# A change to a kernel

A Trainium2 kernel in raw Bass. Each change is traced through the code before it is run; then its result is given, and at the end why.

## The inputs

From the reference program:

~~~python
D_MODEL = 1024
BATCH = 1
SEQ = 256
DEPTH = 2
D_MIX = D_MODEL
HG_HEADS = 4
HG_WIDTH = D_MIX // 4
HG_HEAD_DIM = HG_WIDTH // HG_HEADS
HG_KEY_DIM = 64
HG_CHUNK = 16
LRU_WIDTH = D_MIX // 4
LRU_BLOCKS = 4
LRU_BLOCK_DIM = LRU_WIDTH // LRU_BLOCKS
CONV_WIDTH = 4
LRU_C = 8.0
DA_WIDTH = D_MIX - HG_WIDTH - LRU_WIDTH
DA_HEADS = 4
DA_HEAD_DIM = DA_WIDTH // (2 * DA_HEADS)
Q_BLOCK = 128
D_FF = 3584
N_EXPERTS = 8
TOP_K = 2
N_DENSE = (DEPTH + 1) // 2
N_MOE = DEPTH // 2
DN_ALPHA = (2.0 * DEPTH) ** 0.25
DN_BETA = (8.0 * DEPTH) ** -0.25
EPS = 1e-5
PROJ_SIZES = (HG_HEADS * HG_KEY_DIM, HG_HEADS * HG_KEY_DIM, HG_WIDTH, HG_WIDTH,
              LRU_WIDTH, LRU_WIDTH, DA_WIDTH, DA_WIDTH, DA_WIDTH)
PROJ_SPLITS = tuple(sum(PROJ_SIZES[:i + 1]) for i in range(len(PROJ_SIZES) - 1))
D_PROJ = sum(PROJ_SIZES)
kernel_name = 'hybrid_hgrn2_rglru_diffattn_moe_deepnorm'
~~~

The reference program's inputs, by name, type and shape:

~~~text
x: float32 [1, 256, 1024]
w_in: float32 [2, 1024, 3072]
w_out: float32 [2, 1024, 1024]
hg_lb_logits: float32 [2, 256]
hg_norm_g: float32 [2, 256]
lru_conv_w: float32 [2, 4, 256]
lru_conv_b: float32 [2, 256]
lru_wa: float32 [2, 4, 64, 64]
lru_ba: float32 [2, 256]
lru_wx: float32 [2, 4, 64, 64]
lru_bx: float32 [2, 256]
lru_lambda: float32 [2, 256]
da_lq1: float32 [2, 64]
da_lk1: float32 [2, 64]
da_lq2: float32 [2, 64]
da_lk2: float32 [2, 64]
da_norm_g: float32 [2, 512]
ln1_g: float32 [2, 1024]
ln1_b: float32 [2, 1024]
ln2_g: float32 [2, 1024]
ln2_b: float32 [2, 1024]
ffn_wg: float32 [1, 1024, 3584]
ffn_wu: float32 [1, 1024, 3584]
ffn_wd: float32 [1, 3584, 1024]
router_w: float32 [1, 1024, 8]
moe_wg: float32 [1, 8, 1024, 3584]
moe_wu: float32 [1, 8, 1024, 3584]
moe_wd: float32 [1, 8, 3584, 1024]
~~~

## The kernel

This version passes the check below. Parts that the changes do not touch are left out, as marked.

~~~python
import math
from contextlib import ExitStack
import concourse.bass as bass
from concourse import mybir
P = 128
SLOT_RAW = 3
SLOT_SPLIT = 3
AHEAD = 3
PIECE = 2048
FAR = -3.0e38
def decoder_trunk(nc, x, w_in, w_out, hg_lb_logits, hg_norm_g, lru_conv_w, lru_conv_b, lru_wa, lru_ba,
                  lru_wx, lru_bx, lru_lambda, da_lq1, da_lk1, da_lq2, da_lk2, da_norm_g,
                  ln1_g, ln1_b, ln2_g, ln2_b, ffn_wg, ffn_wu, ffn_wd, router_w, moe_wg, moe_wu, moe_wd, out):
# ... lines 14 to 16 left out
    _, SEQ, D = x.shape
    DEPTH = w_in.shape[0]
    TB = SEQ // P
    DC = D // P
    NCOL = w_in.shape[2] // 256
    F = ffn_wg.shape[2]
    FB = F // 512
# ... lines 24 to 33 left out
    assert (SEQ, D, DEPTH, NCOL, FB * 512, E) == (256, 1024, 2, 12, 3584, 8)
# ... lines 35 to 38 left out
    N_MIX = NCOL + len(OUT_ORDER)
    N_FFN = 6 * FB
    MIX0 = [l * (N_MIX + N_FFN) for l in range(DEPTH)]
    DENSE0 = MIX0[0] + N_MIX
    MOE0 = MIX0[1] + N_MIX
    NB = FB // 2 + 1
    ITEM0 = MOE0 + 12
    SEAM0 = ITEM0 + N_FFN - 14
    RING, ONCE, FIRST = 14, 7, 2
    assert N_FFN % RING == 0 and N_FFN % SLOT_SPLIT == 0
    TURN = N_FFN // FB
    assert TURN % SLOT_RAW == 0 and TURN % SLOT_SPLIT == 0
    C_LB, C_HGN, C_CW, C_CB, C_BA, C_BX, C_LAM, C_DAN, N_VEC = 0, 4, 8, 24, 28, 32, 36, 40, 48
    ctx = ExitStack()
    with ctx:
        def sb(name, shape, dt=f32, where=ctx):
            return where.enter_context(nc.sbuf_tensor(name, shape, dt))
# ... lines 56 to 62 stand in the diff
        mixT_hi = sb("mixT_hi", [P, DC * SEQ], f32r)
        with ExitStack() as places:
            once_t = [sb(f"once{k}", [P, PIECE], f32, places) for k in range(SLOT_SPLIT + 2)]
        w_hi = [sb(f"w_hi{k}", [P, PIECE], f32r) for k in range(SLOT_SPLIT)]
        mixT_lo = sb("mixT_lo", [P, DC * SEQ], f32r)
        actT_lo = sb("actT_lo", [P, DC * SEQ], f32r)
        raw = ring_t[0:SLOT_RAW]
        norm_gb = sb("norm_gb", [P, 2, D])
        xres = sb("xres", [P, TB, D])
        ident = sb("ident", [P, P])
        ident_alpha = sb("ident_alpha", [P, P])
        iota_row = sb("iota_row", [P, P])
        before = sb("before", [P, P], bf16)
# ... lines 76 to 85 left out
        with ExitStack() as places:
            gate_a = sb("gate_a", [P, DEPTH, 2, P], f32, places)
            gate_x = sb("gate_x", [P, DEPTH, 2, P], f32, places)
# ... lines 89 to 105 left out
        with ExitStack() as mixer_only:
# ... lines 107 to 138 left out
            dv = [run[n][:, :].rearrange("p (t n) -> p t n", t=TB) for n in (2, 1)]
            prob1 = shared[:, :, :].rearrange("p a n -> p (a n)").rearrange(
                "p (m h k) -> p m h k", m=2, h=DA_HEADS)
            prob0 = sides_t[:, :, :].rearrange("p m (h k) -> p m h k", h=DA_HEADS)
            hsq, hout = rel
# ... lines 144 to 150 stand in the diff
        once_more.append(sb("once_more1", [P, PIECE]))
        hid_sig = sb("hid_sig", [P, 1024])
        hid1 = sb("hid1", [P, 512])
        picked_next = sb("picked_next", [P, SEQ + 1])
        logit = sb("logit", [P, TB, E])
# ... lines 156 to 181 left out
        with ExitStack() as places:
            first_t = [sb(f"first{k}", [P, PIECE], f32, places) for k in range(FIRST)]
        with ExitStack() as places:
            sb("w_hi_above", [P, PIECE], f32, places)
            mix_hi = w_hi + [sb("w_hi3", [P, PIECE], f32r, places)]
        xg_tok = sb("xg_tok", [P, D])
        hid = sb("hid0", [P, 1024])
        keep += [sb(f"keep{n}", [P, 2 * SEQ], bf16) for n in (1, 2)]
        vec_rows = sb("vec_rows", [N_VEC, P])
        sb("first_end", [P, PIECE - 5 * P])
        hid2 = [hid[:, 0:512], hid1[:, :]]
# ... lines 193 to 201 left out
        sel_tmp = sel_area[:, 4 * COLS * E:8 * COLS * E].rearrange("p (k t c e) -> p k t c e", k=2, t=TB, c=COLS)
        above = sel_area[:, 8 * COLS * E:8 * COLS * E + E * E].rearrange("p (a b) -> p a b", a=E)
        def last_bank(t, h):
            return bank[3 if t + h == 0 else 4 + 2 * t + h]
        bank = [ctx.enter_context(nc.psum_tensor(f"bank{k}", [P, 512], f32)) for k in range(8)]
# ... lines 207 to 212 stand in the diff
        x_in = [sem(f"x_in{t}") for t in range(TB)]
        vec_in, gate_in, lam_in, norm_in, rw_in, stored = [
            sem(n) for n in "vec_in gate_in lam_in norm_in rw_in stored".split()]
        consts, consts2, lam_taken, vecT_done, vec_done, lam_exp, lam_done, lamB_done, lx_blank = [
            sem(n) for n in "consts consts2 lam_taken vecT_done vec_done lam_exp lam_done lamB_done lx_blank".split()]
        sums_done, x_ready, xT_done, xT_hi_ready, xT_lo_ready, norm_used = [
            sem(n) for n in "sums_done x_ready xT_done xT_hi_ready xT_lo_ready norm_used".split()]
        taken, f_ready, logf_done, qk_ready, rel_done, exp_done, side_done, level_done, level_taken = [
            sem(n) for n in ("taken f_ready logf_done qk_ready rel_done exp_done side_done "
                             "level_done level_taken").split()]
        xc_ready, gates_done, act_lru, tanh_done, root_in, root_done, gelu_in, gelu_sig, lru_out, lru_hi = [
            sem(n) for n in ("xc_ready gates_done act_lru tanh_done root_in root_done gelu_in gelu_sig "
                             "lru_out lru_hi").split()]
        score_done, score_taken, max_done, prob_done, ratio_done, w_done, wT_done, wT_taken = [
            sem(n) for n in "score_done score_taken max_done prob_done ratio_done w_done wT_done wT_taken".split()]
        hpv_done, hsq_done, hms_done, hstd_done, hgate_done, hout_done, hT_done, hT_hi_ready, mix_lo = [
            sem(n) for n in "hpv_done hsq_done hms_done hstd_done hgate_done hout_done hT_done hT_hi_ready mix_lo".split()]
        dpv_done, dsq_done, dms_done, dstd_done, dout_done, dT_done, dT_hi_ready = [
            sem(n) for n in "dpv_done dsq_done dms_done dstd_done dout_done dT_done dT_hi_ready".split()]
        soft_ready, decay_done, var_done, ln_std = [sem(n) for n in "soft_ready decay_done var_done ln_std".split()]
        d_silu, d_h, d_hi, d_lo = [sem(n) for n in "d_silu d_h d_hi d_lo".split()]
        x_whole, x_whole_end, logit_done, gap_done, gap_exp, m_gate = [
            sem(n) for n in "x_whole x_whole_end logit_done gap_done gap_exp m_gate".split()]
        routed_done, rank_done, items_done, xs_done, xs_free = [
            sem(n) for n in "routed_done rank_done items_done xs_done xs_free".split()]
        m_pick, m_pickT, m_pick_out, m_slot, m_gath, m_xg_tok, m_xgT, m_xg_hi, m_xg_lo, m_back, m_acc = [
            sem(n) for n in ("m_pick m_pickT m_pick_out m_slot m_gath m_xg_tok m_xgT m_xg_hi m_xg_lo "
                             "m_back m_acc").split()]
        m_silu, m_h, m_T, m_T_hi, m_T_lo, m_y_full, m_y_half = [
            sem(n) for n in "m_silu m_h m_T m_T_hi m_T_lo m_y_full m_y_half".split()]
        dve_step, act_step, pool_step = sem("dve_step"), sem("act_step"), sem("pool_step")
        def ring(c, turns=0):
            return c % SLOT_RAW, c % SLOT_SPLIT, 16 * (c // SLOT_RAW + 1) + 16 * (TURN // SLOT_RAW) * turns, c + TURN * turns
        actT = [t[:, :].rearrange("p (c t) -> p c t", c=DC) for t in (actT_hi, actT_lo)]
        xg_hi, xg_lo = actT_lo[:, 0:DC * P], actT_lo[:, DC * P:2 * DC * P]
# ... lines 248 to 261 stand in the diff
            k = c - MOE0 - FIRST - RING
            return k if isinstance(i, int) and i == 0 and 0 <= k < ONCE else None
        def first_of(c, i):
            return c - MOE0 if isinstance(i, int) and i == 0 and c - MOE0 < FIRST else None
        def early(c, i):
# ... lines 267 to 276 stand in the diff
            return SEAM0 + p if p < 8 else SEAM0 + p + 2 if p < 12 else SEAM0 + p - 32 if p >= 40 else ITEM0 + p - 12
        def lin(p):
            return at(p) - N_FFN if p < 12 else at(p)
        mixT = [t[:, :].rearrange("p (c t) -> p c t", c=DC) for t in (mixT_hi, mixT_lo)]
        x_whole_t = ring_t[SLOT_RAW + AHEAD + SLOT_SPLIT][:, :].rearrange("p (c t) -> p c t", c=DC)
# ... lines 282 to 284 left out
            return actT[k][:, 4 * (q % 2):4 * (q % 2) + 4, q // 2 * P:(q // 2 + 1) * P]
        def round_heads(r):
            return (1, (2 * r, 2 * r + 1)) if r < 2 else (0, tuple(range(DA_HEADS)))
        in_v = w_in.rearrange("l (c p) (b n) -> l b p c n", p=P, n=256)
        out_v = w_out.rearrange("l (q c p) n -> l q p c n", p=P, c=2)
# ... lines 290 to 302 stand in the diff
            def load(c, src, turns=0, reuse=True):
                slot, _, _, n = ring(c, turns)
                if reuse:
                    sp.wait_ge(lo_ready, n - SLOT_RAW + 1)
                dst = raw[slot][:, :].rearrange("p (c n) -> p c n", c=src.shape[1])
                sp.dma_start(dst, src).then_inc(full[slot], 16)
            def load_router():
                sp.dma_start(rw[:, :, :], router_w[0].rearrange("(c p) e -> p c e", p=P)).then_inc(rw_in, 16)
            def load_mixer(l):
                for j in range(NCOL):
                    if l == 0 and j == 0:
                        for t in range(TB):
                            sp.dma_start(xres[:, t, :], x[0, t * P:(t + 1) * P, :]).then_inc(x_in[t], 16)
                        for h in range(2):
                            dst = raw[0][:, h * 1024:(h + 1) * 1024].rearrange("p (c n) -> p c n", c=4)
                            sp.dma_start(dst, in_v[0, ORDER[0], :, 4 * h:4 * h + 4, :]).then_inc(full[0] if h else first_in, 16)
                        for k, v in enumerate((da_lq1, da_lk1, da_lq2, da_lk2)):
                            sp.dma_start(lam_rows[:, k, :], v.rearrange("(a l) d -> a (l d)", a=1)).then_inc(lam_in, 16)
                        continue
                    load(MIX0[l] + j, in_v[l, ORDER[j]], reuse=MIX0[l] + j >= SLOT_RAW)
                    if l and j in FIRST_AT:
                        load_first(FIRST_AT[j])
                for j, q in enumerate(OUT_ORDER):
                    load(MIX0[l] + NCOL + j, out_v[l, q])
# ... lines 327 to 333 stand in the diff
                    sp.wait_ge(used, c - RING - ONCE + 1)
                elif k >= RING:
                    where, landed = once_w[once_of(c, i)], got_once[once_of(c, i)]
                    if k == RING:
                        sp.wait_ge(used, MIX0[1] + NCOL)
                    elif k == RING + SLOT_SPLIT + 2:
                        sp.wait_ge(mix_lo, 4 * DEPTH)
                    elif k == RING + SLOT_SPLIT + 3:
                        sp.wait_ge(dpv_done, DEPTH)
                    else:
                        sp.wait_ge(used, MOE0 + min(k - RING - 3, 0))
                elif k < 0:
                    where, landed = first_t[first_of(c, i)][:, :], got_first[first_of(c, i)]
# ... lines 347 to 365 stand in the diff
                        load_piece(c + q, i, moe_up_v[m][e, :, 2 * q:2 * q + 2, 1024 * b:1024 * b + 1024], first=first)
                else:
# ... lines 368 to 375 stand in the diff
                elif k < ITEM0 + 4 - MOE0:
                    load_up(ITEM0, 1, 0, 1, 0, True, (k % 4,))
                elif k < ITEM0 + 8 - MOE0:
                    load_down(ITEM0 + 4, 0, 0, 0, True, (k % 4,))
                else:
# ... lines 381 to 385 left out
            def load_rest(e, i, last, first=False):
                load_up(ITEM0 + 8, 0, e, 2, i, first, (3,) if first else range(4))
                load_up(ITEM0 + 12, 1, e, 2, i, first)
                load_down(ITEM0 + 16, e, 1, i, first)
                load_up(ITEM0 + 20, 0, e, 3, i, first)
                load_up(ITEM0 + 22, 1, e, 3, i, first)
                load_down(ITEM0 + 24, e, 2, i, first)
# ... lines 393 to 401 left out
            with sp.Fori(0, FB) as fb:
                for h in range(2):
                    for m in range(2):
                        load(DENSE0 + 2 * h + m, up_v[m][2 * fb + h], fb)
                for h in range(2):
# ... lines 407 to 413 stand in the diff
            n_first = sp.value_load(item_i[0:1, 0:1], min_val=1, max_val=1 + OVER)
            def expert(col):
                return sp.value_load(item_i[0:1, bass.ds(col + 1, 1)], min_val=0, max_val=E - 1)
            def next_item(col, next_col, i, last=False):
                e = expert(col)
# ... lines 419 to 421 left out
            with sp.Fori(0, n_first) as i:
# ... lines 423 to 429 left out
            for q in range(2 * TB):
                sp.wait_ge(x_ready, 2 * TB * (2 * DEPTH - 1) + q + 1)
                cols = slice(q % 2 * 512, (q % 2 + 1) * 512)
                sp.dma_start(out[0, q // 2 * P:(q // 2 + 1) * P, cols], xres[:, q // 2, cols]).then_inc(stored, 16)
            sp.wait_ge(stored, 16 * 2 * TB)
        @block.gpsimd
        def _(pool):
# ... lines 437 to 445 left out
            step(pool.memset(ident[:, :], 0.0))
            pool.affine_select(out=ident[:, :], in_=ident[:, :], pattern=[[-1, P]], compare_op=ALU.not_equal,
                               fill=1.0, base=0, channel_multiplier=1).then_inc(consts, 1)
            def load_gates():
                for g, t in ((lru_wa, gate_a), (lru_wx, gate_x)):
                    step(pool.memset(t[:, :, :, :], 0.0))
                    view = g.rearrange("l (c h) i j -> h i (l c) j", h=2)
                    for h in range(2):
                        rows = slice(64 * h, 64 * h + 64)
# ... lines 455 to 461 left out
            for n in range(2 * DEPTH):
# ... lines 463 to 469 left out
                step(pool.tensor_scalar(ident_alpha[:, :], ident[:, :], ALPHA, None, ALU.mult))
# ... lines 471 to 514 left out
        def _(pe):
            def product(o, a, b, first, last):
                pe.matmul(o, a[0], b[0], start=first, stop=False, skip_group_check=True)
                pe.matmul(o, a[1], b[0], start=False, stop=False, skip_group_check=True)
                return pe.matmul(o, a[0], b[1], start=False, stop=last, skip_group_check=True)
            def piece(c, width, turns=0):
                _, k, _, n = ring(c, turns)
                pe.wait_ge(lo_ready, n + 1)
                return [t[:, :].rearrange("p (c n) -> p c n", n=width) for t in (w_hi[k], w_lo[k])]
# ... lines 524 to 531 left out
            def add_residual(first, t, h, start=False):
                pe.matmul(bank[first + 2 * t + h][:, :], ident_alpha[:, :], xres[:, t, h * 512:(h + 1) * 512],
                          start=start, stop=False, skip_group_check=True)
            def transpose_x(n):
                for q in range(2 * TB):
# ... lines 537 to 549 left out
                    for c in range(4):
                        last = pe.transpose(bank[q][:, c * P:(c + 1) * P],
                                            xres[:, t, (4 * h + c) * P:(4 * h + c + 1) * P], ident[:, :])
# ... lines 553 to 570 left out
            def route_x():
                def turn(q):
                    pe.wait_ge(x_ready, 2 * TB * (2 * DEPTH - 2) + q + 1)
                    for c in range(4):
                        last = pe.transpose(bank[q][:, c * P:(c + 1) * P],
                                            xres[:, q // 2, (4 * (q % 2) + c) * P:(4 * (q % 2) + c + 1) * P], ident[:, :])
# ... lines 577 to 595 left out
            def first_projection():
                w = [t[:, :].rearrange("p (c n) -> p c n", n=256) for t in (w_hi[0], w_lo[0])]
                for g in range(2):
                    o, s = bank[0][:, g * 256:(g + 1) * 256], slice(g * P, (g + 1) * P)
# ... lines 600 to 611 left out
                    for c in range(DC):
                        if g == 0 and c % 4 == 0:
                            pe.wait_ge(lo_ready if c else first_lo, 1)
                        last = pe.matmul(o, w[1][:, c, s], actT[0][:, c, :], start=False, stop=c == DC - 1,
                                         skip_group_check=True)
                last.then_inc(used, 1)
            def second_projection():
                pe.wait_ge(hi_ready, 2)
                w = [t[:, :].rearrange("p (c n) -> p c n", n=256) for t in (w_hi[1], w_lo[1])]
                for g in range(2):
                    o, s = bank[1][:, g * 256:(g + 1) * 256], slice(g * P, (g + 1) * P)
# ... lines 623 to 626 left out
                    if g == 0:
                        pe.wait_ge(lo_ready, 2)
# ... lines 629 to 631 left out
                last.then_inc(used, 1)
            def project(l, j):
# ... lines 634 to 655 left out
                last.then_inc(used, 1)
            def level(l, m):
# ... lines 658 to 665 left out
                for c in range(2):
                    if m == HG_LEVELS - 1:
                        for h in range(2):
                            r = slice(64 * h, 64 * h + 64)
# ... lines 670 to 672 left out
                    for t in range(TB):
                        q = 2 * t + c
                        s = slice(c * SEQ + t * P, c * SEQ + (t + 1) * P)
                        for h in range(2):
                            r = slice(64 * h, 64 * h + 64)
# ... lines 678 to 693 left out
            def scores(l, r):
# ... lines 695 to 699 left out
                for h in range(2 if r < 2 else DA_HEADS):
                    for m in range(2):
                        rows = slice(64 * m, 64 * m + 64)
# ... lines 703 to 717 left out
            def out_project(l, j, between=None):
# ... lines 719 to 726 left out
                last.then_inc(used, 1)
            def out_project_attention(l):
                for t in range(TB):
                    for h in range(2):
                        for j in (2, 3):
# ... lines 732 to 736 left out
                            if t and h:
                                last.then_inc(used, 1)
# ... lines 739 to 751 left out
            def transpose_weights(k, w):
                for h in range(DA_HEADS):
                    last = pe.transpose(bank[k][:, h * P:(h + 1) * P], w[:, h, :], ident[:, :])
# ... lines 755 to 757 left out
            for l in range(DEPTH):
                transpose_x(2 * l)
                if l == 0:
                    pe.wait_ge(vec_in, 16 * 8)
                    pe.transpose(bank[7][:, 0:N_VEC], vec_rows[:, :], ident[0:N_VEC, 0:N_VEC]).then_inc(vecT_done, 1)
# ... lines 763 to 788 left out
                for c in range(2):
                    for t in range(TB):
                        last = pe.transpose(bank[4][:, c * SEQ + t * P:c * SEQ + (t + 1) * P],
                                            hout[:, :].rearrange("p (t n) -> p t n", t=TB)[:, t, c * P:(c + 1) * P],
                                            ident[:, :])
# ... lines 794 to 810 left out
                for h in range(DA_HEADS):
                    for t in range(TB):
                        last = pe.transpose(bank[4 + h // 2][:, (h % 2) * SEQ + t * P:(h % 2) * SEQ + (t + 1) * P],
                                            dout[:, t, h * P:(h + 1) * P], ident[:, :])
# ... lines 815 to 823 left out
                def gate_up(fb):
                    for k in range(4):
# ... lines 826 to 835 left out
                        last.then_inc(used, 1)
# ... lines 837 to 841 left out
                with pe.Fori(0, FB - 1) as fb:
                    gate_up(fb)
                    for h in range(2):
# ... lines 845 to 849 left out
                        last.then_inc(used, 1)
                gate_up(FB - 1)
                ws = []
                for h in range(2):
                    ws.append(piece(DENSE0 + 4 + h, D, FB - 1))
                    pe.wait_ge(d_lo, 2 * (FB - 1) + h + 1)
# ... lines 856 to 859 left out
                for n in range(2):
                    for h in range(2):
                        last = down_part(ws[h], h, 1, n)
                        if n:
                            last.then_inc(used, 1)
# ... lines 865 to 875 left out
            def split_piece(f, p, width):
                pe.wait_ge(lo_ready, split_count(f, p))
                return [t.rearrange("p (c n) -> p c n", n=width)
                        for t in (hi_of(f, p)[:, :], ring_lo[slot_of(at(p))])]
            def whole_piece(c, width, i):
                k = first_of(c, i)
                if k is not None:
                    pe.wait_ge(got_first[k], 16)
                    return first_t[k][:, :].rearrange("p (c n) -> p c n", n=width)
                k = once_of(c, i)
# ... lines 886 to 892 stand in the diff
                    w = split_piece(f, p + q, 1024 if wide else 512)
                    for k in range(2 if wide else 4):
                        c = 2 * q + k if wide else 4 * q + k
                        for n in range(2 if wide else 1):
                            last = product(bank[m + n][:, :], [a[:, c, :] for a in xg],
                                           [t[:, k, 512 * n:512 * n + 512] for t in w], c == 0, c == DC - 1)
                    last.then_inc(used, 1)
            def up_half(c0, m, i, wide=True):
                width = 512 if wide else 256
                for q in range(4 if wide else 2):
                    w = whole_piece(c0 + q, 2 * width, i)
                    for k in range(2 if wide else 4):
                        c = 2 * q + k if wide else 4 * q + k
                        for r in range(2):
                            last = pe.matmul(bank[m][HALF * r:HALF * r + HALF, 0:width],
                                             xh[:, c % 4, HALF * (c // 4):HALF * (c // 4) + HALF],
                                             w[:, k, width * r:width * r + width], start=c == 0, stop=c == DC - 1,
                                             skip_group_check=True, tile_position=(0, HALF * r))
                    last.then_inc(used, 1)
# ... lines 912 to 923 stand in the diff
                for d in pieces:
                    w = split_piece(f, p + d, D)
                    for k in range(2):
                        for m in range(2):
                            last = product(bank[4 + m][:, :], [t[:, 2 * d + k, :] for t in hT],
                                           [t[:, k, m * 512:(m + 1) * 512] for t in w],
                                           first and d + k == 0, False)
                    last.then_inc(used, 1)
            def down_half(c, n, i, wide=True, first=False, pieces=range(4), hTh=hTh):
                pe.wait_ge(m_T_lo, n)
                for d in pieces if wide else range(2):
                    w = whole_piece(c + d, D, i)
                    r, j = (d // 2, d % 2) if wide else (d, 0)
                    for k in range(2):
                        for m in range(2):
                            last = pe.matmul(bank[4][HALF * m:HALF * m + HALF, :],
                                             hTh[:, 2 * j + k, HALF * r:HALF * r + HALF],
                                             w[:, k, m * 512:(m + 1) * 512],
                                             start=first and d + k == 0, stop=False, skip_group_check=True,
                                             tile_position=(0, HALF * m))
                    last.then_inc(used, 1)
            def take_pick(n):
                pe.wait_ge(m_gate, n)
                for t in range(TB):
                    pe.transpose(bank[3][:, t * P:(t + 1) * P], pick[:, t, :], ident[:, :])
# ... lines 949 to 969 left out
            def transpose_gathered_full(n):
                pe.wait_ge(m_xg_tok, n)
                for c in range(DC):
                    last = pe.transpose(bank[6 + c // 4][:, c % 4 * P:(c % 4 + 1) * P],
                                        xg_tok[:, c * P:(c + 1) * P], ident[:, :])
                last.then_inc(m_xgT, 1)
            def transpose_gathered_half(n, rows=xg_tok):
                pe.wait_ge(m_xg_tok, n)
                for c in range(4):
                    last = pe.transpose(bank[7][:, c * P:(c + 1) * P], rows[:, c * P:(c + 1) * P], ident[:, :])
# ... lines 980 to 986 left out
            def scatter_half(g):
                pe.wait_ge(m_y_half, g + 1)
                for t in range(TB):
                    for h in range(2):
                        rows = slice(HALF * h, HALF * h + HALF)
                        pe.matmul(bank[4 + 2 * t + h][:, :], pickT[rows, t * P:(t + 1) * P],
                                  y_tok[rows, 0:512], start=True, stop=True).then_inc(m_back, 1)
            def full_item(i, f):
                n = NB * i
                pe.wait_ge(m_h, n + 1)
                up_full(f, 12, 2, pieces=(0, 1))
                pe.wait_ge(m_acc, 4 * i + 4)
                turn_full(n + 1)
                up_full(f, 12, 2, pieces=(2, 3))
                down_full(f, 16, n + 1, first=True)
# ... lines 1002 to 1015 left out
            def half_first(i):
                n = NB * i
# ... lines 1018 to 1020 left out
                down_half(ITEM0 + 4, n + 1, i, first=True)
# ... lines 1022 to 1026 left out
            def half_last(i, gather, transpose_gathered):
                n = NB * i
# ... lines 1029 to 1035 left out
            def last_half(i, g):
                n = NB * i
                half_first(i)
                for t in range(TB):
                    for h in range(2):
                        pe.matmul(last_bank(t, h)[:, :], ident[:, :], xres[:, t, h * 512:(h + 1) * 512],
# ... lines 1042 to 1046 left out
                down_half(ITEM0 + 24, n + 3, i, pieces=(0, 1))
                turn_half(n + 4, False)
                down_half(ITEM0 + 24, n + 3, i, pieces=(2,))
                down_half(ITEM0 + 24, n + 3, i, pieces=(3,))
                down_half(SEAM0, n + 4, i, False, hTh=hT_last)
                pe.wait_ge(m_y_half, g + 1)
                for t in range(TB):
                    for h in range(2):
                        rows = slice(HALF * h, HALF * h + HALF)
# ... lines 1056 to 1060 left out
            def seam_full_half(i, f):
                n = NB * i
# ... lines 1063 to 1071 left out
            def seam_half_full(i, g, f_next):
                n = NB * i
# ... lines 1074 to 1084 left out
            def seam_half_half(i, g):
                n = NB * i
# ... lines 1087 to 1099 left out
            up_half(MOE0, 0, 0)
            up_half(MOE0 + 4, 1, 0)
            pe.wait_ge(m_silu, 1)
            up_half(MOE0 + 8, 0, 0)
# ... lines 1104 to 1124 left out
        def _(act):
# ... lines 1126 to 1130 left out
            def hi(c, turns=0):
                slot, k, landed, n = ring(c, turns)
                act.wait_ge(full[slot], landed)
                if c >= SLOT_SPLIT:
                    act.wait_ge(used, n - SLOT_SPLIT + 1)
                act.activation(w_hi[k][:, :], raw[slot][:, :], ACT.Copy).then_inc(hi_ready, 1)
            def first_part(h):
                s = slice(h * 1024, (h + 1) * 1024)
                act.wait_ge(full[0] if h else first_in, 16)
                act.activation(w_hi[0][:, s], raw[0][:, s], ACT.Copy).then_inc(hi_ready if h else first_hi, 1)
# ... lines 1141 to 1147 left out
            def xT_hi(n, parts=range(2 * TB)):
                for q in parts:
# ... lines 1150 to 1172 left out
            def recurrent_gates(l):
                act.wait_ge(gates_done, l + 1)
                for c in range(2):
                    s = slice(c * SEQ, (c + 1) * SEQ)
# ... lines 1177 to 1185 left out
                for c in range(2):
                    s = slice(c * SEQ, (c + 1) * SEQ)
# ... lines 1188 to 1197 left out
            for l in range(DEPTH):
# ... lines 1199 to 1210 left out
                for j in range(NCOL):
# ... lines 1212 to 1214 left out
                    act.wait_ge(used, MIX0[l] + j + 1)
# ... lines 1216 to 1221 left out
                    elif kind == HF:
                        act.activation(logf[:, :], b[:, :], ACT.Sigmoid)
                        done = act.activation(hk[:, :], b[:, :], ACT.Sigmoid, scale=-1.0)
                    elif kind == HI:
                        done = act.activation(hv[:, :, :], b3, ACT.Copy)
                    elif kind == HG:
                        act.activation(hgate, b3, ACT.Copy)
                        done = act.activation(hgate_sig, b3, ACT.Sigmoid)
                    elif kind == LX:
# ... lines 1231 to 1233 left out
                    elif kind == LG:
# ... lines 1235 to 1238 left out
                    elif kind in (DQ, DQ + 1):
                        h = 2 * (kind - DQ)
                        done = act.activation(dq[:, h:h + 2, :], b3, ACT.Copy)
                    elif kind in (DK, DK + 1):
# ... lines 1243 to 1258 left out
                    if j == 8:
                        act.wait_ge(lru_out, l + 1)
                        act.activation(mixT_hi[:, 2 * SEQ:4 * SEQ], lr[:, :], ACT.Copy).then_inc(lru_hi, 1)
# ... lines 1262 to 1275 left out
                for c in range(2):
                    last = act.activation(mixT_hi[:, c * SEQ:(c + 1) * SEQ], bank[4][:, c * SEQ:(c + 1) * SEQ],
# ... lines 1278 to 1290 left out
                for h in range(DA_HEADS):
                    last = act.activation(mixT_hi[:, (4 + h) * SEQ:(5 + h) * SEQ],
# ... lines 1293 to 1309 left out
                def hidden(fb, h):
                    act.wait_ge(used, DENSE0 + 2 * h + 2 + TURN * fb)
                    act.activation(hid_sig[:, 0:512], bank[2 * h][:, :], ACT.Silu).then_inc(d_silu, 1)
                    act.wait_ge(d_h, 2 * fb + h + 1)
                    act.activation(mixT_hi[:, h * 512:(h + 1) * 512], hid2[h], ACT.Copy).then_inc(d_hi, 1)
# ... lines 1315 to 1321 left out
                with act.Fori(0, FB - 1) as fb:
                    blocks(fb)
                    hi(DENSE0 + 7, fb)
                blocks(FB - 1)
                norm_std(1, 0)
                hi(DENSE0 + 7, FB - 1)
# ... lines 1328 to 1330 left out
            act.wait_ge(x_ready, 2 * TB * (2 * DEPTH - 1))
            for t in range(TB):
                act.activation(xs[:, t, :], xres[:, t, :], ACT.Copy).then_inc(xs_done, 1)
            act.wait_ge(gap_done, 1)
            act.activation(gates[:, 0, :], gates[:, 3, :], ACT.Exp).then_inc(gap_exp, 1)
# ... lines 1336 to 1342 stand in the diff
                act.wait_ge(used, done)
                act.wait_ge(m_h, n - 1)
                for k in range(2 if wide else 1):
                    last = act.activation(hid_sig[:, k * 512:(k + 1) * 512], bank[k][:, :], ACT.Silu)
                last.then_inc(m_silu, 1)
            def silu_half(n, done, wide=True, first=False):
                act.wait_ge(used, done)
                if not first:
                    act.wait_ge(m_h, n - 1)
                width = 512 if wide else 256
                act.activation(hid_sig[:, 0:width], bank[0][:, 0:width], ACT.Silu).then_inc(m_silu, 1)
            def turned_full(n, wide=True):
                act.wait_ge(m_T, n)
                for k in range(2 if wide else 1):
# ... lines 1357 to 1377 left out
            def output_full(n, done):
                act.wait_ge(used, done)
# ... lines 1380 to 1383 left out
            def output_half(n, done):
                act.wait_ge(used, done)
                act.wait_ge(m_slot, n)
                act.activation(y_tok[:, 0:512], bank[4][:, :], ACT.Copy, scale=gate_slot[:, :]).then_inc(m_y_half, 1)
            def full_item(i, f):
                n, c = NB * i, N_FFN * i
# ... lines 1390 to 1410 left out
            def half_first(i):
                n, c = NB * i, N_FFN * i
                silu_half(n + 2, SILU_AT[1] + c)
                silu_half(n + 3, SILU_AT[2] + c)
            def half_last(i, rows=None):
                n, c = NB * i, N_FFN * i
# ... lines 1417 to 1426 left out
            def seam_full_half(i, f):
                n, c = NB * i, N_FFN * i
# ... lines 1429 to 1434 left out
            def seam_half_full(i, f_next):
                n, c = NB * i, N_FFN * i
# ... lines 1437 to 1445 left out
            def seam_half_half(i):
                n, c = NB * i, N_FFN * i
# ... lines 1448 to 1453 left out
            silu_half(1, MOE0 + 4, first=True)
# ... lines 1455 to 1476 left out
            act.wait_ge(used, SEAM0 + 2 + N_FFN * i)
# ... lines 1478 to 1482 left out
        def _(dve):
# ... lines 1484 to 1488 left out
            def lo(c, turns=0):
                slot, k, _, n = ring(c, turns)
                dve.wait_ge(hi_ready, n + 1)
                dve.tensor_tensor(w_lo[k][:, :], raw[slot][:, :], w_hi[k][:, :].bitcast(f32),
                                  ALU.subtract).then_inc(lo_ready, 1)
# ... lines 1494 to 1524 left out
            def residual_norm(n, first, count_used):
                def sums(t, h):
                    return bank[first + 2 * t + h]
                for t in range(TB):
                    for h in range(2):
                        if t and h:
                            dve.wait_ge(used, count_used)
# ... lines 1532 to 1555 left out
            def take_level(l, m):
                dve.wait_ge(level_done, HG_LEVELS * l + m + 1)
                w = 1 << max(m - 1, 0)
                for h in range(2):
# ... lines 1560 to 1564 left out
                    if m == 0:
                        mask = ident[:, :].unsqueeze(1).to_broadcast((P, 4, P))
# ... lines 1567 to 1610 left out
            def scale_heads(first, heads, width, o):
                for t in range(TB):
                    s = bank[first + t][:, 0:heads * width].rearrange("p (g w) -> p g w", w=width)
# ... lines 1614 to 1645 left out
            for l in range(DEPTH):
                m0 = MIX0[l]
                if l == 0:
                    xT_lo(0)
                    for h in range(2):
                        part = slice(h * 1024, (h + 1) * 1024)
                        dve.wait_ge(hi_ready if h else first_hi, 1)
                        dve.tensor_tensor(w_lo[0][:, part], raw[0][:, part], w_hi[0][:, part].bitcast(f32),
                                          ALU.subtract).then_inc(lo_ready if h else first_lo, 1)
# ... lines 1655 to 1659 left out
                for c in range(2 if l else 0):
                    s = slice(c * SEQ, (c + 1) * SEQ)
# ... lines 1662 to 1664 left out
                for c in range(2 if l else 0):
                    s = slice(c * SEQ, (c + 1) * SEQ)
# ... lines 1667 to 1677 left out
                for j in range(4):
                    made = []
                    for c in range(2):
                        w = vec[:, C_CW + 8 * l + 2 * j + c:C_CW + 8 * l + 2 * j + c + 1]
                        src = lx[:, c, j:j + SEQ]
                        if j == 0:
                            b = vec[:, C_CB + 2 * l + c:C_CB + 2 * l + c + 1]
                            last = mark(dve.tensor_scalar(xc[:, c, :], src, w, b, ALU.mult, ALU.add))
                        else:
                            dve.wait_ge(dve_step, conv_step[c])
                            last = mark(dve.scalar_tensor_tensor(xc[:, c, :], src, w, xc[:, c, :], ALU.mult, ALU.add))
# ... lines 1689 to 1692 left out
                for m in range(1, HG_LEVELS):
# ... lines 1694 to 1717 left out
                    if m in (5, 6):
                        s = slice((m - 5) * SEQ, (m - 4) * SEQ)
# ... lines 1720 to 1723 left out
                    if m == 7:
                        dve.wait_ge(lru_hi, l + 1)
                        s = slice(2 * SEQ, 4 * SEQ)
                        dve.tensor_tensor(mixT_lo[:, s], lr[:, :], mixT_hi[:, s].bitcast(f32),
# ... lines 1728 to 1752 left out
                for c in range(2):
                    s = slice(c * SEQ, (c + 1) * SEQ)
                    g = vec[:, C_HGN + 2 * l + c:C_HGN + 2 * l + c + 1]
                    last = dve.scalar_tensor_tensor(mixT_lo[:, s], bank[4][:, s], g, mixT_hi[:, s].bitcast(f32),
# ... lines 1757 to 1767 left out
                for h in range(DA_HEADS):
                    if h % 2 == 0:
                        dve.wait_ge(dT_hi_ready, 2 * l + h // 2 + 1)
                    s = slice((4 + h) * SEQ, (5 + h) * SEQ)
                    last = dve.scalar_tensor_tensor(mixT_lo[:, s], bank[4 + h // 2][:, (h % 2) * SEQ:(h % 2 + 1) * SEQ],
                                                    da_g[:, 4 * l + h:4 * l + h + 1], mixT_hi[:, s].bitcast(f32),
# ... lines 1774 to 1783 left out
                def hidden(fb, h):
# ... lines 1785 to 1787 left out
                    s = slice(h * 512, (h + 1) * 512)
                    dve.tensor_tensor(mixT_lo[:, s], hid2[h], mixT_hi[:, s].bitcast(f32),
# ... lines 1790 to 1797 left out
                with dve.Fori(0, FB - 1) as fb:
                    blocks(fb)
                    lo(DENSE0 + 7, fb)
                blocks(FB - 1)
                residual_norm(1, 4, DENSE0 + N_FFN)
                xT_lo(2)
                lo(DENSE0 + 7, FB - 1)
# ... lines 1805 to 1829 left out
            choose_rows(slice(0, 1), iota_half[:, :])
# ... lines 1831 to 1843 left out
            choose_gates(slice(0, 1))
# ... lines 1845 to 1900 left out
            def lo_part(f, p):
                slot = slot_of(at(p))
                dve.wait_ge(hi_ready, split_count(f, p))
                dve.tensor_tensor(ring_lo[slot], ring_w[slot], hi_of(f, p)[:, :].bitcast(f32),
                                  ALU.subtract).then_inc(lo_ready, 1)
            def hidden_full(n, done, wide=True):
                dve.wait_ge(m_silu, n)
                dve.wait_ge(used, done)
                for k in range(2 if wide else 1):
                    s = slice(k * 512, (k + 1) * 512)
                    last = dve.tensor_tensor(hid[:, s], hid_sig[:, s], bank[2 + k][:, :], ALU.mult)
                last.then_inc(m_h, 1)
            def hidden_half(n, done, wide=True):
                dve.wait_ge(m_silu, n)
                dve.wait_ge(used, done)
                width = 512 if wide else 256
                dve.tensor_tensor(hid[:, 0:width], hid_sig[:, 0:width], bank[1][:, 0:width], ALU.mult).then_inc(m_h, 1)
            def turned_full(f, b, wide=True):
                for k in range(2 if wide else 1):
                    s = slice(k * 512, (k + 1) * 512)
# ... lines 1921 to 1923 left out
            def turned_half(n, wide=True, to=2, hTh=hTh):
                dve.wait_ge(m_T, n)
                k = 4 if wide else 2
                dve.tensor_copy(hTh[:, 0:k, :].rearrange("p k r -> p (k r)"), bank[to][:, 0:k * P]).then_inc(m_T_lo, 1)
# ... lines 1928 to 1930 left out
            def gathered_full(f):
                for k in range(2):
                    s = slice(k * 512, (k + 1) * 512)
# ... lines 1934 to 2008 left out
            dve.wait_ge(used, MOE0 + 1)
# ... lines 2010 to 2061 left out
~~~

## The check

Each version is built for the chip and then run in the instruction-level simulator with its race detector on. The run must end, and the outputs must be finite and agree with the reference within bounds. A version can fail by a data race, a semaphore race, a deadlock, NaN or inf, wrong values, a read of memory that it has not written, or a refusal by the build. The simulator fills memory that was never written with NaN and refuses most reads of bytes that still belong to an earlier tile.

## Change 1, to the kernel above

~~~diff
--- before.py
+++ after.py
@@ -56,7 +56,12 @@
         def sem(name):
             return ctx.enter_context(nc.semaphore(name))
         with ExitStack() as places:
-            ring_t = [sb(f"raw{k}", [P, PIECE], f32, places) for k in range(SLOT_RAW + AHEAD + SLOT_SPLIT + 2)]
+            ring_t, pair_t = [], {}
+            for name, n in (("raw0", 2), ("raw2", 1), ("raw3", 1), ("raw4", 2), ("raw6", 2), ("raw8", 1), ("raw9", 1),
+                            ("raw10", 1)):
+                t = sb(name, [P, n * PIECE], f32, places)
+                ring_t += [t[:, k * PIECE:(k + 1) * PIECE] for k in range(n)]
+                pair_t[name] = t[:, :]
         part_t = [sb(f"part{k}", [P, PIECE], f32r) for k in range(SLOT_RAW + AHEAD)]
         w_lo = [sb(f"w_lo{k}", [P, PIECE], f32r) for k in range(SLOT_SPLIT)]
         actT_hi = sb("actT_hi", [P, DC * SEQ], f32r)
@@ -144,7 +149,9 @@
             dsq = shared[:, 0:2, :]
             dout = shared[:, 2:4, :]
         with ExitStack() as places:
-            extra_t = [sb(f"extra{k}", [P, PIECE], f32, places) for k in range(3)]
+            extra_t = [sb("extra0", [P, PIECE], f32, places)]
+            pair_t["extra1"] = sb("extra1", [P, 2 * PIECE], f32, places)[:, :]
+            extra_t += [pair_t["extra1"][:, k * PIECE:(k + 1) * PIECE] for k in range(2)]
         extra_part = [sb(f"extra_part{k}", [P, PIECE], f32r) for k in range(3)]
         once_more = [sb("once_more0", [P, PIECE])]
         gate_slot = sb("gate_slot", [P, 1])
@@ -207,6 +214,7 @@
         full = [sem(f"full{k}") for k in range(SLOT_RAW)]
         first_in, first_hi, first_lo = sem("first_in"), sem("first_hi"), sem("first_lo")
         got = [sem(f"got{k}") for k in range(RING)]
+        got_pair = {k: sem(f"got_pair{k}") for k in (1, 5, 7, 9)}
         got_once = [sem(f"got_once{k}") for k in range(ONCE)]
         got_first = [sem(f"got_first{k}") for k in range(FIRST)]
         hi_ready, lo_ready, used = sem("hi_ready"), sem("lo_ready"), sem("used")
@@ -248,14 +256,13 @@
         hT_hi, hT_lo = mixT_lo[:, 0:8 * P], mixT_lo[:, 8 * P:16 * P]
         xg = [t.rearrange("p (c t) -> p c t", c=DC) for t in (xg_hi, xg_lo)]
         hT = [t.rearrange("p (c t) -> p c t", c=8) for t in (hT_hi, hT_lo)]
-        places = [SLOT_RAW + k for k in range(AHEAD)] + [(MOE0 + k) % SLOT_RAW for k in range(SLOT_RAW)] + [
-            SLOT_RAW + AHEAD + (MOE0 + k) % SLOT_SPLIT for k in range(SLOT_SPLIT)] + [
-            SLOT_RAW + AHEAD + SLOT_SPLIT + 1, SLOT_RAW + AHEAD + SLOT_SPLIT]
-        parts = part_t + w_lo + [actT_hi, mixT_hi]
-        ring_w = [ring_t[k][:, :] for k in places]
+        parts = part_t + w_lo + [actT_hi, mixT_hi] + extra_part
+        tiles = ring_t + extra_t
+        places = [3, 4, 5, 11, 2, 0, 1, 12, 13, 6, 7, 8, 10, 9]
+        assert MOE0 % SLOT_RAW == 2 and MOE0 % SLOT_SPLIT == 2 and len(places) == RING
+        ring_w = [tiles[k][:, :] for k in places]
         ring_lo = [parts[k][:, :] for k in places]
-        ring_w[SLOT_RAW + AHEAD:SLOT_RAW + AHEAD] = [t[:, :] for t in extra_t]
-        ring_lo[SLOT_RAW + AHEAD:SLOT_RAW + AHEAD] = [t[:, :] for t in extra_part]
+        PAIRS = {1: "raw4", 5: "raw0", 7: "extra1", 9: "raw6"}
         once_w = [once_t[SLOT_SPLIT + 1][:, :]] + [once_t[(MOE0 + k) % SLOT_SPLIT][:, :] for k in range(SLOT_SPLIT)] + [
             once_t[SLOT_SPLIT][:, :]] + [t[:, :] for t in once_more]
         def once_of(c, i):
@@ -267,10 +274,25 @@
             return isinstance(i, int) and i == 0 and c - MOE0 - FIRST < RING
         def slot_of(c, i=None):
             return c - MOE0 - FIRST if early(c, i) else (c - MOE0 - FIRST - ONCE) % RING
-        def landed_at(c, i):
-            if early(c, i):
-                return 16
-            return 16 * ((c - MOE0 - FIRST - ONCE) // RING + 1) + 16 * (N_FFN // RING) * i
+        def first_time(c, i):
+            return isinstance(i, int) and i == 0 and c - MOE0 < FIRST + RING + ONCE
+        def paired(p):
+            return 16 <= p < 20 or 28 <= p < 32 or 38 <= p < 40
+        def steady(p):
+            return (p - FIRST - ONCE) % RING
+        def landing(c, i):
+            if first_time(c, i):
+                return got[slot_of(c, i)], 16
+            item, p = divmod(c - MOE0, N_FFN)
+            if paired(p):
+                a = steady(p) - p % 2
+                turns = [q for q in range(0, N_FFN, 2) if paired(q) and steady(q) == a]
+                signal, had = got_pair[a], 0
+            else:
+                turns = [q for q in range(N_FFN) if not paired(q) and steady(q) == steady(p)]
+                signal, had = got[steady(p)], 1
+            had += sum(q <= p for q in turns) - sum(q < FIRST + RING + ONCE for q in turns) + item * len(turns)
+            return signal, 16 * had + 16 * len(turns) * i
         SILU_AT = [SEAM0 + 4, ITEM0, ITEM0 + 12, ITEM0 + 22]
         HID_AT = [SEAM0 + 8, ITEM0 + 4, ITEM0 + 16, ITEM0 + 24]
         def at(p):
@@ -290,13 +312,15 @@
         up_v = [w[0].rearrange("(c p) (b n) -> b p c n", p=P, n=256) for w in (ffn_wg, ffn_wu)]
         down_v = ffn_wd[0].rearrange("(q c p) n -> q p c n", p=P, c=2)
         moe_up_v = [w[0].rearrange("e (c p) n -> e p c n", p=P) for w in (moe_wg, moe_wu)]
-        moe_down_v = moe_wd[0].rearrange("e (q p c) n -> (e q) p (c n)", p=P, c=2)
+        moe_pair_v = moe_wd[0].rearrange("e (q p c) n -> (e q) p (c n)", p=P, c=4)
+        moe_end_v = moe_wd[0].rearrange("e (q p c) n -> (e q) p (c n)", p=P, c=2)
         def split_count(f, p):
             return MOE0 + N_FFN * f + p + 1
         def hi_of(f, p):
             return mix_hi[(N_FFN * f + p) % len(mix_hi)]
-        def hid_cols(k):
-            return slice(256 * (k // 2) + k % 2, 256 * (k // 2 + 1), 2)
+        def hid_cols(k, wide):
+            n = 4 if wide else 2
+            return slice(P * n * (k // n) + k % n, P * n * (k // n + 1), n)
         block = ctx.enter_context(nc.Block())
         @block.sync
         def _(sp):
@@ -327,7 +351,7 @@
             def load_piece(c, i, src, flat=False, first=False):
                 k = c - MOE0 - FIRST
                 slot = slot_of(c, 0 if first else i)
-                where, landed = ring_w[slot], got[slot]
+                where, landed = ring_w[slot], None if c < MOE0 + FIRST and first else landing(c, 0 if first else i)[0]
                 if not first or k >= 2 * RING + ONCE:
                     sp.wait_ge(used, c + N_FFN * i - RING + 1)
                 elif k >= RING + ONCE:
@@ -347,19 +371,29 @@
                     sp.wait_ge(d_lo, 2 * FB)
                     if k == -1:
                         sp.wait_ge(rel_done, 8 * (DEPTH - 1) + 1)
-                elif AHEAD <= k < AHEAD + SLOT_RAW:
-                    sp.wait_ge(lo_ready, MOE0 + k - AHEAD - SLOT_RAW + 1)
-                elif AHEAD + SLOT_RAW <= k < AHEAD + SLOT_RAW + 2:
+                elif places[k] in (2, 0, 1):
+                    sp.wait_ge(lo_ready, MOE0 - 2 + (places[k] - 2) % SLOT_RAW)
+                elif places[k] in (11, 12):
                     sp.wait_ge(score_done, 3 * DEPTH)
                     sp.wait_ge(mix_lo, 4 * (DEPTH - 1) + 1)
-                elif k == AHEAD + SLOT_RAW + 2:
+                elif places[k] == 13:
                     sp.wait_ge(wT_done, 3 * DEPTH)
-                elif AHEAD + SLOT_RAW + 3 <= k < RING - 1:
-                    sp.wait_ge(used, MOE0 + min(k - RING + 3, 0))
-                elif k == RING - 1:
+                elif places[k] in (8, 6, 7):
+                    sp.wait_ge(used, MOE0 - 2 + (places[k] - 8) % SLOT_SPLIT)
+                elif places[k] == 10:
+                    sp.wait_ge(used, MOE0)
+                elif places[k] == 9:
                     sp.wait_ge(logit_done, TB)
                 dst = where if flat else where.rearrange("p (c n) -> p c n", c=src.shape[1])
                 sp.dma_start(dst, src).then_inc(landed, 16)
+            def load_pair(c, i, src, first):
+                at_end = c + 1 - MOE0
+                if first and at_end < FIRST + 2 * RING + ONCE:
+                    sp.wait_ge(used, c + 1 - RING - ONCE + 1)
+                else:
+                    sp.wait_ge(used, c + 1 + N_FFN * i - RING + 1)
+                a = steady(c - MOE0)
+                sp.dma_start(pair_t[PAIRS[a]], src).then_inc(got_pair[a], 16)
             def load_up(c, m, e, b, i, first=False, pieces=range(4)):
                 if b < NB - 1:
                     for q in pieces:
@@ -368,8 +402,16 @@
                     for q in range(2):
                         load_piece(c + q, i, moe_up_v[m][e, :, 4 * q:4 * q + 4, 1024 * b:1024 * b + 512], first=first)
             def load_down(c, e, b, i, first=False, pieces=range(4)):
-                for d in pieces if b < NB - 1 else range(2):
-                    load_piece(c + d, i, moe_down_v[2 * FB * e + 4 * b + d], True, first)
+                if b == NB - 1:
+                    for d in range(2):
+                        load_piece(c + d, i, moe_end_v[2 * FB * e + 4 * b + d], True, first)
+                    return
+                for d in pieces:
+                    src = moe_pair_v[FB * e + 2 * b + d // 2]
+                    if not paired(c + d - MOE0) or first_time(c + d, 0 if first else i):
+                        load_piece(c + d, i, src[:, d % 2 * PIECE:(d % 2 + 1) * PIECE], True, first)
+                    elif d % 2 == 0:
+                        load_pair(c + d, i, src, first)
             def load_first(k):
                 if k < ITEM0 - MOE0:
                     load_up(MOE0 + k // 4 * 4, k // 4 % 2, 0, k // 8, 0, True, (k % 4,))
@@ -407,7 +449,7 @@
                     load(DENSE0 + 4 + h, down_v[2 * fb + h], fb)
             load_router()
             load_mixer(1)
-            for k in (16, 8, 9, 5, 10, 6, 22, 11, 17, 7, 21, 12, 18, 13, 19, 14, 20, 15):
+            for k in (16, 5, 9, 6, 10, 7, 22, 13, 17, 8, 21, 11, 18, 12, 19, 14, 20, 15):
                 load_first(k)
             load_rest(0, 0, False, True)
             sp.wait_ge(items_done, 1)
@@ -886,7 +928,8 @@
                 if k is not None:
                     pe.wait_ge(got_once[k], 16)
                     return once_w[k].rearrange("p (c n) -> p c n", n=width)
-                pe.wait_ge(got[slot_of(c, i)], landed_at(c, i))
+                signal, n = landing(c, i)
+                pe.wait_ge(signal, n)
                 return ring_w[slot_of(c, i)].rearrange("p (c n) -> p c n", n=width)
             def up_full(f, p, m, wide=True, pieces=range(4)):
                 for q in pieces if wide else range(2):
@@ -912,12 +955,12 @@
             def turn_full(n, wide=True):
                 pe.wait_ge(m_h, n)
                 for k in range(8 if wide else 4):
-                    last = pe.transpose(bank[6 + k // 4][:, k % 4 * P:(k % 4 + 1) * P], hid[:, hid_cols(k)], ident[:, :])
+                    last = pe.transpose(bank[6 + k // 4][:, k % 4 * P:(k % 4 + 1) * P], hid[:, hid_cols(k, wide)], ident[:, :])
                 last.then_inc(m_T, 1)
             def turn_half(n, wide=True, to=2):
                 pe.wait_ge(m_h, n)
                 for k in range(4 if wide else 2):
-                    last = pe.transpose(bank[to][:, k * P:(k + 1) * P], hid[:, hid_cols(k)], ident[:, :])
+                    last = pe.transpose(bank[to][:, k * P:(k + 1) * P], hid[:, hid_cols(k, wide)], ident[:, :])
                 last.then_inc(m_T, 1)
             def down_full(f, p, n, pieces=range(4), first=False):
                 pe.wait_ge(m_T_lo, n)
@@ -1336,7 +1379,8 @@
             def hi_part(f, p, i):
                 c = at(p)
                 back = lin(p) - lin(p - len(mix_hi)) if p >= len(mix_hi) else RING
-                act.wait_ge(got[slot_of(c)], landed_at(c, i))
+                signal, n = landing(c, i)
+                act.wait_ge(signal, n)
                 act.wait_ge(used, c + N_FFN * i - back + 1)
                 act.activation(hi_of(f, p)[:, :], ring_w[slot_of(c)], ACT.Copy).then_inc(hi_ready, 1)
             def silu_full(n, done, wide=True):
~~~

### Trace

1. Hunks in order.
 - Ring tiles: `raw0`, `raw4`, `raw6` become double tensors; `ring_t` holds column slices; `pair_t` is new.
 - `extra1` becomes double.
 - New semaphores `got_pair` for 1, 5, 7, 9.
 - `places`, `parts`, `tiles`, `ring_w`, `ring_lo`, `PAIRS`: new slot-to-tile map.
 - `landed_at` is replaced by `first_time`, `paired`, `steady`, `landing`.
 - `moe_pair_v` (c=4), `moe_end_v` (c=2), `hid_cols(k, wide)`.
 - `load_piece`: semaphore choice and first-fill waits keyed by tile.
 - `load_pair` is new; `load_down` is rewritten.
 - The `load_first` order changes.
 - PE `whole_piece`, `turn_full`, `turn_half` and Scalar `hi_part` use the new helpers.

2. Constants. FB=7, N_FFN=42, MIX0=[0, 58] with four output pieces, DENSE0=16, MOE0=74, ITEM0=86, SEAM0=114. 74%3=2, so the new assert holds for both moduli. Write P for c-MOE0. Downs are P=16..19, 28..31, 36..39. Loop trips cover P=12..53.

3. Memory layout. `ring_t` tiles are 0,1 (raw0), 2, 3, 4,5 (raw4), 6,7 (raw6), 8, 9, 10: eleven pieces of 8 KiB per partition, the old total. The places stack closes, so `part_t` (6), `w_lo` (3), `actT_hi` and `mixT_hi` are allocated over it, apparently giving in-place low parts. `parts[k]` pairs tile k with exactly that overlay, and `extra_part` pairs with 11..13. Old sizes and allocation order persist, so every alias keeps its offset. `x_whole_t` is still `ring_t[9]`. `raw = ring_t[0:SLOT_RAW]` now holds access patterns; the printed uses index them with `[:, ...]`, which is legal. No growth in space.

4. Are pairs adjacent in one tensor? `places = [3,4,5,11,2,0,1,12,13,6,7,8,10,9]`: slots 1,2 are tiles 4,5 = raw4; 5,6 are 0,1 = raw0; 7,8 are 12,13 = extra1; 9,10 are 6,7 = raw6. All match `PAIRS`, low half first. `steady(p)=(p-9)%14`: 16→7, 17→8, 18→9, 19→10, 28→5, 29→6, 30→7, 31→8, 38→1, 39→2. 36→13 and 37→0 are not adjacent, and `paired` rightly leaves them out.

5. First-fill waits (k=P-2). Tile 2,0,1: `MOE0 - 2 + (places[k]-2)%3` gives lo_ready 72,73,74; the old k=3,4,5 gave 72,73,74 for the same tiles. Tiles 8,6,7: used 72,73,74, as before; tile 10: 74; tile 9: logit_done. Extras 11,12 keep `score_done`/`mix_lo`; 13 keeps `wT_done`. Tiles 3,4,5 had no wait in this chain and still have none. Could `places[k]` see a negative k? The `elif k < 0` branch precedes it.

6. Order of first loads. New list 16,5,9,6,10,7,22,13,17,8,21,11,18,12,19,14,20,15 maps the ring entries to tiles 11,12,2,13,0,8,1,6,7,10,9. The old list 8,9,5,10,6,11,7,12,13,14,15 mapped to 11,12,2,13,0,8,1,6,7,10,9. It is the same tile sequence with the once pieces between in the same order, so the SP queue blocks on the same events. Both lists hold 5..22 once each; 0..4 must come from `FIRST_AT`, which is left out and unchanged. None of these waits needs a MoE piece to be used, so no cycle.

7. Counts on `got`. Slot 0: early P=2 gives 16. P=23: turns=[9,23,37], had=1+2-1=2, wait 32; P=37: 48; P=51 (item 1, p=9): 1+1-1+3=4, wait 64. Each equals actual DMAs. Slot 5: turns=[0,14]; P=42: 1+1-2+2=2, right, since P=28 goes to `got_pair`. P=14 at i=1: 1+2-2=1, plus 2, gives 3, right. Slot 7: turns=[2]; P=44: 1+1-1+1=2. Slot 9: [4,32]; P=32: 1+2-1=2. Slot 1: [10,24]; P=24: 2. Every one closes.

8. Counts on `got_pair`. a=7: turns [16,30]. P=30 first: 2-1=1, wait 16; P=31: `a = steady(p) - p % 2` = 7, also 16, one DMA filling both. P=16 at i=1: 1-1=0 plus 2, wait 32, the second DMA. a=9: [18]; i=1: 1-1+1=1. a=5: [28]: i=0 gives 1. a=1: [38]: i=0 gives 1. Initial P=16..19 are `first_time` (P<23), so both sides use once places and `got_once`.

9. Does each side pick the same branch? SP with first=True passes 0; PE's peeled item passes int 0; loops pass a register, for which `isinstance(i, int)` is false on both. P=28, 30, 38 in `load_rest(0,0,False,True)` go to `load_pair`. `load_piece` for P=0,1 has `landed` None, then replaced by `got_first`. Once pieces override `landed` as well.

10. Overwrite protection. First P=28: at_end=29<37, wait `used >= c+1-20`, i.e. early P=8 consumed (slot 6), and P=7 before it. P=38: at_end=39, wait c+1-13, P=25 consumed. Steady: the odd member's predecessor P+1-14 is waited for, which covers the even one because `used` rises in piece order. Early prefetch shrinks by one piece only: from P=38 on, P now waits for P-13 used. PE needs P-13 before P, so no cycle. Before `items_done`, the strongest wait is that of P=39 in the old order, identical.

11. Could an increment arrive ahead of a wait it could falsely satisfy? `got_pair[7]` for the next P=16 is issued only after P=45 is used, long after both P=30 and P=31 were awaited. The Trainium skill's DMA page warns that two in-flight DMAs sharing a semaphore can fill each other's count; here two DMAs on one `got_pair` are never in flight together, and `got[s]` likewise has one occupant, with the pair occupant consumed between.

12. Values. `moe_pair_v` row for piece d, k: 512(2b+d//2)+4p+2(d%2)+k; index FB*e+2b+d//2 is right since 3584/512=7. Wide `hid_cols(2d+k)` starts at 512(d//2)+2(d%2)+k with step 4 and has 128 entries: equal. Half item: hid row 64r+token holds hidden 512r+j; chunk 2j'+k is column 4p+2j'+k with r=d//2, j'=d%2: equal. Narrow: step 2, 256d+2p+k, matches `moe_end_v[14e+12+d]`. At first-time singles, `src[:, d%2*PIECE:...]` selects the same rows.

13. Pair DMA legality: source [128, 4096] contiguous per partition, destination the same shape f32, dim 0 the partitions. The strided transpose operand keeps dim 0 as partitions and a free step of 4, in SBUF fp32: fine. Four more semaphores on roughly 140 stay below the 256 on the core, of which some are reserved.

14. Left out: the `pieces` passed by `next_item` and the loop at lines 381-385 and 419-429. A call splitting a pair oddly would only load if it names the even member; nothing printed does otherwise, and single-piece calls in `load_first` hit first_time pieces only.

15. Weighing. No fault was found. The riskiest access is the pair DMA over two slots; the two waits on `used` in `load_pair` close it, and `landing` counts agree on every slot tried. The forecast is a pass, with residual risk in the omitted loop lines.

Verdict before the run: it passes the check (chance of passing: 90 in 100).

### Result

The version passed the check. It also gave the right result on a Trainium2 chip.

## Why change 1 passed

A near version failed with a data race:

~~~text
RaceCondition: Single-core race (core 0)
WRITE(raw0) without proper synchronization with prior op READ(raw0) which is PE instruction #3530, but this WRITE is only synchronized with PE instructions through #3529. The current op is SDMA packets on HWDGE queue of SP (qSPDynamicHW) engines 0,1,2,3,4,5,6,7,8,9,10,11,12,13,14,15 (#110 on engine 0).
Prior Instruction I-5012 :  PE Matmult wait:S[got5]>=16 out=[dt.float32@bank1_set:[[512, 64], [1, 512]]] in=[dt.float32@raw0_set:[[4096, 128], [1, 512]], dt.float32@xh_set+320:[[512, 128], [1, 64]]] start_tensor_calc=False stop_tensor_calc=False tile_size=(128, 64) tile_position=(0, 0) 
[cut]
~~~

From that version to this one:

~~~diff
--- before.py
+++ after.py
@@ -390,5 +390,5 @@
                 at_end = c + 1 - MOE0
                 if first and at_end < FIRST + 2 * RING + ONCE:
-                    sp.wait_ge(used, c + 1 - FIRST - RING - ONCE + 1)
+                    sp.wait_ge(used, c + 1 - RING - ONCE + 1)
                 else:
                     sp.wait_ge(used, c + 1 + N_FFN * i - RING + 1)
~~~

The tightest place is the first double DMA over memory that still has early readers. P (`c - MOE0`) runs from `MOE0` = 74. Early pieces 7 and 8 sit in slots 5 and 6, the two halves of `raw0` (`PAIRS` gives `5: "raw0"`). Pieces 16 to 22 then go to the once places, so pair 28/29 is the next owner of both halves.

`load_pair` waits `used >= c + 1 - RING - ONCE + 1`. With c = 102 that is 83, which means pieces up to 8 are consumed. For pair 30/31 it is 85, piece 10.

The near version subtracted `FIRST` as well. It waited for 81, which covers only pieces up to 6. Its message shows `WRITE(raw0)` by SP against PE #3530, ordered only through #3529. The read waits `S[got5]>=16` and writes `bank1`, which fits the first matmul of piece 7 in `up_half(MOE0 + 4, 1, 0)`. That the write is pair 28/29 follows from the slot map; the message does not number the piece.

The deciding rule comes from the code and the message: a DMA may overwrite a buffer that another engine's instructions read, here PE's matmuls, only after a wait that covers the last of them. The odd member's wait covers both halves because `used` counts PE products in piece order.

The trace in hindsight. The forecast was right. Step 10 decided it: at_end = 29 < 37, wait 83, piece 8 consumed. This is the same wait that the near version loosened to 81. The counts in steps 7 and 8 recompute correctly, including 64 for P=51 and 32 for P=16 of the next item.

Step 2 is false in "Downs are P=16..19, 28..31, 36..39". The narrow down pieces are missing: P=40 and 41 at `SEAM0` in the last item (`down_half(SEAM0, n + 4, i, False, hTh=hT_last)`), P=48 and 49 at `SEAM0 + 8` in the others. The verdict does not depend on it.

Step 2's loop range and step 14's `pieces` arguments rested on left-out lines, and step 9's peeled item partly did. The pass settles these for the tested run. Step 3's "apparently" about the overlays is also settled for that run.

To carry over. When two ring slots are merged under one DMA, recompute for its first use which earlier piece last read each half, including the turns diverted to other buffers, and check that the consumption wait covers the later one.
